# A change to a kernel

A Trainium2 kernel in Tile. Each change is traced through the code before it is run; then its result is given, and at the end why.

## The inputs

From the reference program:

~~~python
D_MODEL = 2048
BATCH = 1
SEQ = 256
DEPTH = 1
DEC_BATCH = 8
DEC_SEQ = 8
PAST_LEN = 2048
PAGE_SIZE = 128
MIX_WIDTH = D_MODEL
LRU_WIDTH = MIX_WIDTH // 2
LRU_BLOCKS = 8
LRU_BLOCK = LRU_WIDTH // LRU_BLOCKS
CONV_WIDTH = 4
LRU_C = 8.0
RWKV_WIDTH = MIX_WIDTH - LRU_WIDTH
RWKV_HEAD = 64
RWKV_HEADS = RWKV_WIDTH // RWKV_HEAD
DECAY_LORA = 64
A_LORA = 64
G_LORA = 160
SHIFT_WIDTH = 3 * RWKV_WIDTH + DECAY_LORA + A_LORA + G_LORA
P_TOTAL = 2 * LRU_WIDTH + SHIFT_WIDTH
RWKV_SPLITS = [RWKV_WIDTH, 2 * RWKV_WIDTH, 3 * RWKV_WIDTH,
               3 * RWKV_WIDTH + DECAY_LORA, 3 * RWKV_WIDTH + DECAY_LORA + A_LORA]
DECAY_SCALE = math.exp(-0.5)
N_MEM = 256
X_HEADS = 4
X_HEAD_DIM = D_MODEL // X_HEADS
D_FF = 4 * D_MODEL
LN_EPS = 1e-5
GN_EPS = 64e-5
ALPHA = (2 * DEPTH) ** 0.25
BETA = (8 * DEPTH) ** -0.25
kernel_name = "hymba_rglru_rwkv7_memxattn_step"
~~~

The reference program's inputs, by name, type and shape:

~~~text
x_prompt: float32 [1, 256, 2048]
x_sample: float32 [8, 8, 2048]
mem_prompt: float32 [1, 256, 2048]
cache_mem_k: float32 [1, 8, 256, 4, 512]
cache_mem_v: float32 [1, 8, 256, 4, 512]
state_lru_h: float32 [1, 8, 1024]
state_lru_conv: float32 [1, 8, 3, 1024]
state_rwkv_S: float32 [1, 8, 16, 64, 64]
state_rwkv_shift: float32 [1, 8, 3360]
w_in: float32 [1, 2048, 5408]
lru_conv_w: float32 [1, 4, 1024]
lru_conv_b: float32 [1, 1024]
lru_wa: float32 [1, 8, 128, 128]
lru_ba: float32 [1, 1024]
lru_wx: float32 [1, 8, 128, 128]
lru_bx: float32 [1, 1024]
lru_L: float32 [1, 1024]
rwkv_mu: float32 [1, 3360]
rwkv_w0: float32 [1, 1024]
rwkv_w_up: float32 [1, 64, 1024]
rwkv_a0: float32 [1, 1024]
rwkv_a_up: float32 [1, 64, 1024]
rwkv_g_up: float32 [1, 160, 1024]
rwkv_k_k: float32 [1, 1024]
rwkv_k_a: float32 [1, 1024]
rwkv_r_k: float32 [1, 16, 64]
rwkv_ln_w: float32 [1, 1024]
rwkv_ln_b: float32 [1, 1024]
w_out: float32 [1, 2048, 2048]
ln1_g: float32 [1, 2048]
ln1_b: float32 [1, 2048]
xa_wq: float32 [1, 2048, 2048]
xa_wk: float32 [1, 2048, 2048]
xa_wv: float32 [1, 2048, 2048]
xa_wo: float32 [1, 2048, 2048]
ln2_g: float32 [1, 2048]
ln2_b: float32 [1, 2048]
mlp_w1: float32 [1, 2048, 8192]
mlp_w2: float32 [1, 8192, 2048]
ln3_g: float32 [1, 2048]
ln3_b: float32 [1, 2048]
~~~

## The kernel

This version passes the check below. Parts that the changes do not touch are left out, as marked.

~~~python
import math
from contextlib import ExitStack
import numpy as np
import concourse.bass as bass
import concourse.tile as tile
from concourse import mybir
F32 = mybir.dt.float32
F32R = mybir.dt.float32r
AF = mybir.ActivationFunctionType
ALU = mybir.AluOpType
AX = mybir.AxisListType
PSUM = bass.MemoryType.PSUM
DRAM = bass.MemoryType.DRAM
D = 2048
NTOK = 320
NP = 256
KT = 16
HD = 64
NPAIR = 8
ALPHA = 2.0 ** 0.25
DECAY = math.exp(-0.5)
LN_EPS = 1e-5
GN_EPS = 64e-5
XSCALE = 512 ** -0.5
LRU_C = 8.0
T_CODE = [24, 25, 26]
WIN_TILES = []
# ... lines 28 to 30 left out
def _groups(n, first):
    g, m = [], 0
    while m < n:
        s = first if m == 0 else 1
        g.append((m, s))
        m += s
    return g
G_IN = _groups(len(WIN_TILES), 4)
G_SQ = _groups(16, 4)
G_V = [(0, 4), (4, 4), (8, 4), (12, 4)]
G_1 = _groups(16, 1)
G_WO = [(0, 4), (4, 2)] + [(m, 1) for m in range(6, 16)]
C_ID, C_BO, C_ONE, C_ML, C_MU = 0, 128, 256, 384, 384 + 320
C_BM = C_MU + 256
C_MB = C_BM + 8
C_N = C_MB + 64
def _const_block():
# ... lines 48 to 54 left out
    same = (t[:, None] // 8 == t[None, :] // 8).astype(np.float32)
# ... lines 56 to 58 left out
    c[:, C_ML:C_ML + 320] = np.tile(ml.reshape(64, 320), (2, 1))
    c[:, C_MU:C_MU + 256] = np.tile(mu.reshape(64, 256), (2, 1))
    c[:, C_BM:C_BM + 8] = (p[:, None] % 64 // 8 == np.arange(8)[None, :])
    off = (t[:, None] // 32 == t[None, :] // 32) & (t[:, None] // 16 > t[None, :] // 16)
    c[:, C_MB:C_MB + 64] = np.tile(off, (2, 1))
    return c
VEC = {}
# ... lines 66 to 72 left out
NVEC = _n
DER = {}
# ... lines 75 to 79 left out
NDER = _n
NTMP = 18
NPB = 3
MARGIN = 0.3
QUEUE = 0.7
NKV = 8
TB = 80
class Sched:
    def __init__(self):
        self.clock = 0.0
        self.free = {"V": 0.0, "A": 0.0, "G": 0.0}
        self.tasks = []
        self.cur = None
        self.poll = lambda: None
# ... lines 94 to 120 left out
    def pick(self, n, costs):
        t = self.clock if self.cur is None else max(self.clock, self.cur.t)
        return min(costs, key=lambda e: max(self.free[e], t) + costs[e][0] + costs[e][1] * n)
    def dma(self, t=2.5):
        if self.cur is not None:
            self.cur.t = max(self.clock, self.cur.t) + t
    def add(self, gen, name=None, after=0.0, eng=None):
        self.tasks.append(Task(gen, name, self.clock + after, eng is None, eng))
    def run(self, gen, name=None):
        task = Task(gen, name, self.clock)
        self.tasks.append(task)
        self.step(task)
    def alive(self, name):
        return any(t.name == name for t in self.tasks)
    def step(self, task):
        prev, self.cur = self.cur, task
        task.t = max(task.t, self.clock)
        try:
            x = next(task.gen)
            task.pe = x == PE
            task.eng = x if x in self.free else None
            if isinstance(x, float):
                task.t = max(task.t, self.clock) + x
        except StopIteration:
            self.tasks.remove(task)
        self.cur = prev
# ... lines 147 to 164 left out
    def drain(self, upto=None, until=None):
        while self.tasks and (upto is None or self.alive(upto)) and not (until and until()):
            t = min(self.tasks, key=lambda t: t.t)
            if t.pe:
                self.clock = max(self.clock, t.t)
            self.step(t)
class Task:
    def __init__(self, gen, name, t, pe=True, eng=None):
        self.gen, self.name, self.t, self.pe, self.eng = gen, name, t, pe, eng
PE = "PE"
class Eng:
    def __init__(self, eng, e, sch):
        self._x = (eng, e, sch)
    def __getattr__(self, op):
        eng, e, sch = self._x
        f = getattr(eng, op)
        def call(*a, **k):
            r = f(*a, **k)
            sch.account(e, op, a, k)
            return r
        return call
class Stream:
    def __init__(self, nc, sch, A, tt, raw, hp, lp, srcs, ahead_load, ahead_conv):
        self.nc, self.sch, self.A, self.tt = nc, sch, A, tt
        self.raw, self.hp, self.lp = raw, hp, lp
        self.srcs = srcs
        self.al, self.ac = ahead_load, ahead_conv
        self.n_load = self.n_conv = 0
        self.r, self.c = {}, {}
        self.pend = []
        sch.poll = self.poll
    def poll(self, upto=None):
        while self.pend:
            k, t, h, l, when = self.pend[0]
            if when > self.sch.clock and (upto is None or k > upto):
                return
            self.pend.pop(0)
            cur, self.sch.cur = self.sch.cur, None
            self.tt(l, t, h.bitcast(F32), ALU.subtract)
            self.sch.cur = cur
    def load(self):
        k = self.n_load
        t = self.raw.tile([128, 1024], F32, name="wraw")
        self.nc.sync.dma_start(t, self.srcs[k])
        self.r[k] = t
        self.n_load += 1
    def conv(self):
        k = self.n_conv
        t = self.r.pop(k)
        h = self.hp.tile([128, 1024], F32R, name="wh")
        l = self.lp.tile([128, 1024], F32R, name="wl")
        cur, self.sch.cur = self.sch.cur, None
        self.A.copy(h, t)
        self.sch.cur = cur
        self.pend.append((k, t, h, l, self.sch.free["A"]))
        self.c[k] = (h, l)
        self.n_conv += 1
    def get(self, i):
        while self.n_load < min(len(self.srcs), i + 1 + self.al):
            self.load()
        while self.n_conv < min(self.n_load, i + 1 + min(i, self.ac)):
            self.conv()
        self.poll(i)
        return self.c.pop(i)
def body(ctx, tc, I, O):
    nc = tc.nc
    ctx.enter_context(tc.manual_schedule())
    sch = Sched()
    V, A, G, T = (Eng(e, n, sch) for e, n in ((nc.vector, "V"), (nc.scalar, "A"), (nc.gpsimd, "G"), (nc.tensor, "T")))
    mult, add, sub, mx = ALU.mult, ALU.add, ALU.subtract, ALU.max
    def cols(ap):
        n = 1
        for d in ap.shape[1:]:
            n *= d
        return n
    def copy(out, in_):
        if sch.pick(cols(out), {"V": (0.12, 1.06e-3), "A": (0.22, 0.75e-3)}) == "V":
            V.tensor_copy(out, in_)
        else:
            A.copy(out, in_)
    def tt(out, a, b, op):
        e = sch.pick(cols(out), {"V": (0.12, 1.06e-3), "G": (0.15, 2.1e-3)})
        (V if e == "V" else G).tensor_tensor(out, a, b, op=op)
    cst = ctx.enter_context(tc.tile_pool(name="cst", bufs=1))
    up = ctx.enter_context(tc.tile_pool(name="units", bufs=1))
    rawp = ctx.enter_context(tc.tile_pool(name="wraw", bufs=4))
    hp = ctx.enter_context(tc.tile_pool(name="wh", bufs=3))
    lp = ctx.enter_context(tc.tile_pool(name="wl", bufs=3))
    psp = ctx.enter_context(tc.tile_pool(name="ps", bufs=8, space=PSUM))
    drp = ctx.enter_context(tc.tile_pool(name="dr", bufs=1, space=DRAM))
    def ax():
        return psp.tile([128, 512], F32, name="ps")
    K = cst.tile([128, C_N], F32, name="K")
    W = cst.tile([128, NVEC], F32, name="W")
    E = cst.tile([128, NDER], F32, name="E")
    ident = K[:, C_ID:C_ID + 128]
    bones = K[:, C_BO:C_BO + 128]
    ones = K[:, C_ONE:C_ONE + 128]
    ML = K[:, C_ML:C_ML + 320].rearrange("p (c s) -> p c s", c=5)
    MU = K[:, C_MU:C_MU + 256].rearrange("p (c a t) -> p c a t", c=2, a=2)
    BM = K[:, C_BM:C_BM + 8]
    MB = K[:, C_MB:C_MB + 64]
    def vec(name, i, w=1):
        return W[:, VEC[name] + i:VEC[name] + i + w]
    def der(name, i=0, w=1):
        return E[:, DER[name] + i:DER[name] + i + w]
    sh_out = cst.tile([128, 27, 9], F32, name="sh_out")
    cv_out = cst.tile([128, 8, 9, 3], F32, name="cv_out")
    h_out = cst.tile([128, 8, 9], F32, name="h_out")
    srcs = []
    base = {}
    def reg(key, name, i0, n):
        base[key] = len(srcs)
        srcs.extend(I[name][i0 + i] for i in range(n))
# ... lines 279 to 290 left out
    def mm_piece(i, p, g, act, N, ps, after=None):
# ... lines 292 to 306 left out
    def mm_group(first, g, act, N, after=None):
        ps = [ax() for _ in range(g)]
        for p in range(2 * g):
            mm_piece(first + p, p, g, act, N, ps, after)
        return ps
    def linear(name, groups, act, N, epilogue, last=None):
        pos = base[name]
        for m0, g in groups:
            ps = mm_group(pos, g, act, N, last if (m0, g) == groups[-1] else None)
            pos += 2 * g
            for i in range(g):
                epilogue(m0 + i, ps[i])
    def unit(i, n=NTOK, dt=F32R):
        return up.tile([128, 4, n], dt, tag=f"u{i}", name=f"u{i}")
    class Act:
        def __init__(self, units, n=NTOK, prod=None):
            self.H = [None] * 4
            self.L = [None] * 4
            self.units, self.n, self.prod = units, n, prod
            self.made = 0
            self.ahead = 2
        def need(self, kt):
            if self.prod is not None:
                while self.made <= min(kt, KT - 1):
                    self.prod(self.made)
                    self.made += 1
        def _get(self, kt):
            q = kt // 4
            if self.H[q] is None:
                self.H[q] = self.units[2 * q](self.n)
                self.L[q] = self.units[2 * q + 1](self.n)
            return q, kt % 4
        def h(self, kt):
            q, r = self._get(kt)
            return self.H[q][:, r, :]
        def l(self, kt):
            q, r = self._get(kt)
            return self.L[q][:, r, :]
        def __call__(self, kt):
            return self.h(kt), self.l(kt)
        def put(self, kt, raw):
            h, l = self(kt)
            A.copy(h, raw)
            tt(l, raw, h.bitcast(F32), sub)
    U = [lambda n, i=i: unit(i, n) for i in range(12)]
    Yraw = [unit(8 + i, dt=F32) for i in range(4)]
    def yt(m):
        return Yraw[m // 4][:, m % 4, :]
# ... lines 355 to 371 left out
        V.tensor_scalar(t1, t0, 2.0, None, op0=add)
# ... lines 373 to 383 left out
        V.scalar_tensor_tensor(t3, t2, 2.0, t3, op0=mult, op1=add)
        V.tensor_scalar(der("sp8", 0, 8), t3, LRU_C, None, op0=mult)
        V.tensor_scalar(der("nsp8", 0, 8), t3, -LRU_C, None, op0=mult)
    mk = drp.tile([16, 128, NP], F32, name="mk")
    mv = drp.tile([128, 2, D], F32, name="mv")
    with ExitStack() as mx_ctx:
        tp = mx_ctx.enter_context(tc.tile_pool(name="tmp", bufs=NTMP))
        pp = mx_ctx.enter_context(tc.tile_pool(name="pair", bufs=NPB))
        p2 = mx_ctx.enter_context(tc.tile_pool(name="pair2", bufs=2))
        p1 = mx_ctx.enter_context(tc.tile_pool(name="one", bufs=1))
        def tmp(n=NTOK):
            return tp.tile([128, 352], F32, name="t")[:, :n]
        xr = {}
        def x_tile(kt):
            xr[kt] = t = tmp()
            nc.sync.dma_start(t, I["x"][kt // 2][:, kt % 2, :])
            if kt % 2 and st.n_load < 4:
                st.load()
            if kt == 7:
                nc.sync.dma_start(W, I["vecs"])
                nc.sync.dma_start(K, I["cst"])
        def x_prod(kt):
            while len(xr) < min(kt + 4, KT):
                x_tile(len(xr))
            X.put(kt, xr[kt])
            if kt == 12:
                sch.add(derive(), "der", 1.0)
        X = Act(U[0:8], prod=x_prod)
        x_tile(0)
        st.load()
        code = p1.tile([128, NTOK], F32, name="code")
        sg = p1.tile([128, 2, NTOK], F32, name="sg")
        d1 = p1.tile([128, NTOK], F32, name="d1")
        nc.gpsimd.memset(d1, 0.0)
        MS = 64 * 16 + 16
        bm = [drp.tile([45 * MS], F32, name=f"bm{i}") for i in range(2)]
        bx = [drp.tile([45 * MS], F32, name=f"bx{i}") for i in range(2)]
# ... lines 421 to 423 left out
        def blocks(t, h):
            return bass.AP(tensor=t.tensor, offset=t.offset + 4 * h * MS, ap=[[64, 64], [8 * MS, 5], [1, 64]])
        def diag(t):
            return bass.AP(tensor=t.tensor, offset=t.offset, ap=[[MS, 40], [64, 16], [1, 16]])
        def shifted(j, ps, out):
            ue = tmp(329)
# ... lines 430 to 434 left out
            dd = tmp(329)
            tt(dd[:, 0:328], ue[:, 0:328], ue[:, 1:329], sub)
            G.tensor_copy(sh_out[:, j, 0:1], ue[:, 256:257])
            G.tensor_copy(sh_out[:, j, 1:9], us[:, :, 8:9].rearrange("p b o -> p (b o)"))
# ... lines 439 to 443 left out
        def codes(i, ps):
            z = tmp()
            yield from shifted(24 + i, ps, z)
            yield
            if i == 0:
                A.activation(code[0:64], z[0:64], AF.Tanh)
                A.copy(code[64:128], z[64:128])
            else:
                o = sg[:, i - 1, :]
                A.activation(o, z, AF.Tanh, scale=0.5)
                yield
                V.tensor_scalar(o, o, 0.5, 0.5, op0=mult, op1=add)
        def starts(ap):
            return [ap[:, 0:NP].rearrange("p (c t) -> p c t", t=64)[:, :, 0],
                    ap[:, NP:NTOK].rearrange("p (b t) -> p b t", t=8)[:, :, 0]]
        def c5(ap):
            return ap.rearrange("p (c t) -> p c t", t=64)
        HS = (slice(0, 64), slice(64, 128))
        LW = {}
        def loras(p):
            LW[p] = p2.tile([128, 128], F32, name="lw")
            nc.sync.dma_start(LW[p], I["lora"][p, :, 0])
        def mm(o, a, b, start=True, stop=True):
            T.matmul(o, a, b, start=start, stop=stop, skip_group_check=True)
        def rwkv(p, zr, zk, zv):
            while sch.alive("codes"):
                yield 0.5
            lw = LW.pop(p)
            k2 = tmp()
            A.activation(k2, zk, AF.Square, scale=vec("kk", p))
            pw, pa = ax(), ax()
            T.matmul(pw[:, :NTOK], lw[0:64, :], code[0:64, :], start=True, stop=True)
# ... lines 476 to 480 left out
            A.activation(wi, th, AF.Exp, scale=0.5 * DECAY, bias=der("pdec"))
            ta, km = th, tmp()
            A.activation(ta, pa[:, :NTOK], AF.Tanh, scale=0.5, bias=der("a0h", p))
            A.activation(km, ta, AF.Identity, scale=der("ka2", p), bias=der("ka1", p))
            for a, b in zip(starts(d1), starts(w)):
                G.tensor_copy(a, b)
                G.memset(b, 0.0)
# ... lines 488 to 491 left out
            G.tensor_scalar(ta, ta, 0.5, 0.5, op0=mult, op1=add)
            V.tensor_mul(km, zk, km)
            rk = tmp()
            V.scalar_tensor_tensor(rk, zr, vec("rk", p), km, op0=mult, op1=mult)
            kk = k2
            V.tensor_scalar(kk, pn[:, :NTOK], 1e-24, None, op0=mx)
            yield PE
            pb = ax()
            T.matmul(pb[:, :NTOK], bones, rk, start=True, stop=True)
            A.activation(kk, kk, AF.Sqrt)
            yield
            bv = pp.tile([128, NTOK], F32, name="bv")
            V.tensor_mul(bv, zv, pb[:, :NTOK])
            P, Pi = rk, w
            V.tensor_tensor_scan(P, w, d1, 0.0, op0=mult, op1=add)
            V.reciprocal(kk, kk)
            V.scalar_tensor_tensor(kk, zk, vec("kk", p), kk, op0=mult, op1=mult)
            yield
            tt(wi, wi, kk, mult)
            tt(kk, kk, ta, mult)
            AR = pp.tile([128, 5, 2, 64], F32, name="AR")
            BK = p1.tile([128, 5, 2, 64], F32, name="BK")
            sch.cur.t -= 1.6
            V.reciprocal(Pi, P)
            V.tensor_mul(BK[:, :, 1, :], c5(km), c5(Pi))
            V.scalar_tensor_tensor(BK[:, :, 0, :], c5(kk), -1.0, c5(Pi), op0=mult, op1=mult)
            V.tensor_mul(AR[:, :, 0, :], c5(P), c5(wi))
            yield PE
            pm = ax()
            for c in range(5):
                for h in HS:
                    mm(pm[h, c * 64:c * 64 + 64], AR[h, c, 0, :], BK[h, c, 0, :])
            M1 = pp.tile([128, 5, 64], F32, name="M1")
            V.tensor_mul(M1, pm[:, :NTOK].rearrange("p (c s) -> p c s", c=5), ML)
            inv = {}
            sch.add(invert(p, M1, inv), ("inv", p), 1.5)
            tt(AR[:, :, 1, :], c5(P), c5(zr), mult)
            PT = pp.tile([128, 12], F32, name="PT")
            G.tensor_copy(PT[:, 0:4], c5(P)[:, 0:4, 63])
            G.tensor_copy(PT[:, 4:12], P[:, NP:NTOK].rearrange("p (b t) -> p b t", t=8)[:, :, 7])
            yield PE
            pt = ax()
            for c in range(4):
                for h in HS:
                    for a in range(2):
                        mm(pt[h, (c * 2 + a) * 64:(c * 2 + a) * 64 + 64], BK[h, c, a, :], ident[h, h])
            BT = pp.tile([128, 4, 2, 64], F32, name="BT")
            yield
            copy(BT, pt.rearrange("p (c a j) -> p c a j", c=4, a=2))
            yield PE
            pv = ax()
            for c in range(4):
                for h in HS:
                    mm(pv[h, c * 64:c * 64 + 64], zv[h, c * 64:c * 64 + 64], ident[h, h])
            VT = pp.tile([128, 4, 64], F32, name="VT")
            yield
            copy(VT, pv[:, :256].rearrange("p (c i) -> p c i", c=4))
            yield PE
            pn1 = ax()
            for c in range(4):
                for h in HS:
                    mm(pn1[h, c * 64:c * 64 + 64], BK[h, c, 0, :], AR[h, c, 1, :])
            N1 = pp.tile([128, 4, 64], F32, name="N1")
            yield
            V.tensor_mul(N1, pn1[:, :256].rearrange("p (c s) -> p c s", c=4),
                         MU[:, 0:1, 1, :].to_broadcast([128, 4, 64]))
            yield PE
            pk2 = ax()
            for c in range(4):
                for h in HS:
                    mm(pk2[h, c * 128:c * 128 + 128], BK[h, c, 1, :], AR[h, c, :, :])
            MN = pp.tile([128, 4, 2, 64], F32, name="MN")
            yield
            V.tensor_mul(MN, pk2.rearrange("p (c a t) -> p c a t", c=4, a=2),
                         MU[:, 0:1].to_broadcast([128, 4, 2, 64]))
            yield PE
            G4 = pp.tile([128, 2, 2, 64], F32, name="G4")
            B4 = pp.tile([128, 2, 64], F32, name="B4")
            UV = pp.tile([128, 2, 64], F32, name="UV")
            p4 = []
            for i, h in enumerate(HS):
                p4.append(ax())
                mm(p4[i][:, 0:128], BK[h, 4, :, :], AR[h, 4, :, :])
                mm(p4[i][:, 128:192], BK[h, 4, :, :], ident[h, h])
                mm(p4[i][64:128, 192:256], zv[h, 256:320], ident[h, h])
            yield
            for i in range(2):
                V.tensor_mul(G4[:, i], p4[i][:, 0:128].rearrange("p (a t) -> p a t", a=2), MU[:, 1])
                copy(B4[:, i], p4[i][:, 128:192])
                copy(UV[64:128, i], p4[i][64:128, 192:256])
            while sch.alive(("rwkv", p - 2)):
                yield 1.0
            lg = p2.tile([128, 2, 128], F32, name="lg")
            nc.sync.dma_start(lg, I["lora"][p, :, 1:3])
            S0 = p2.tile([128, 8, 64], F32, name="S0")
            nc.sync.dma_start(S0, I["S0"][p])
            while "XT" not in inv:
                yield 1.0
            XT = inv["XT"]
            smp = {}
            sch.add(sample(p, S0, AR, XT, G4, B4, UV, PT, smp), ("smp", p))
            yield PE
            po = ax()
            S = None
            for c in range(4):
                pr = ax()
                for h in HS:
                    if c:
                        mm(pr[h, 0:64], AR[h, c, 0, :], S[h, :], True, False)
                    mm(pr[h, 0:64], MN[h, c, 0, :], VT[h, c, :], not c, True)
                R = p2.tile([128, 64], F32, name="R")
                copy(R, pr[:, 0:64])
                if c:
                    ts_ = p2.tile([128, 64], F32, name="ts")
                    G.tensor_scalar(ts_, S, PT[:, c:c + 1], None, op0=mult)
                yield PE
                for h in HS:
                    mm(pr[h, 64:128], XT[h, c, :], R[h, :])
                Uc = p2.tile([128, 64], F32, name="U")
                copy(Uc, pr[:, 64:128])
                yield PE
                for h in HS:
                    mm(pr[h, 128:192], BT[h, c, 0, :], Uc[h, :], True, False)
                    mm(pr[h, 128:192], BT[h, c, 1, :], VT[h, c, :], False, True)
                Sn = p2.tile([128, 64], F32, name="S")
                if c:
                    V.scalar_tensor_tensor(Sn, pr[:, 128:192], PT[:, c:c + 1], ts_, op0=mult, op1=add)
                else:
                    V.tensor_scalar(Sn, pr[:, 128:192], PT[:, 0:1], None, op0=mult)
                for h in HS:
                    q = po[h, c * 64:c * 64 + 64]
                    if c:
                        mm(q, S[h, :], AR[h, c, 1, :], True, False)
                    mm(q, Uc[h, :], N1[h, c, :], not c, False)
                    mm(q, VT[h, c, :], MN[h, c, 1, :], False, True)
                S = Sn
# ... lines 628 to 630 left out
            A.copy(o[:, :NP], po[:, :NP])
            while "po" not in smp:
                yield 1.0
            A.copy(o[:, NP:NTOK], smp["po"][:, 0:64])
            yield PE
            pmn = ax()
# ... lines 637 to 649 left out
            yield
            tt(o, o, q, mult)
            G.tensor_scalar(o, o, vec("lnw", p), vec("lnb", p), op0=mult, op1=add)
            tt(o, o, bv, add)
            yield PE
            pg = ax()
            T.matmul(pg[:, :NTOK], lg[:, 0, :], sg[:, 0, :], start=True, stop=False)
            T.matmul(pg[:, :NTOK], lg[:, 1, :], sg[:, 1, :], start=False, stop=True)
            V.tensor_mul(yt(8 + p), o, pg[:, :NTOK])
        def invert(p, M1, res):
            b = p % 2
# ... lines 661 to 664 left out
            Mp = p1.tile([40, 16, 16], F32, name="Mp")
            Xp = p1.tile([40, 16, 16], F32, name="Xp")
            tt = p1.tile([40, 64], F32, name="tt")
# ... lines 668 to 670 left out
            Mb = p1.tile([128, 5, 64], F32, name="Mb")
# ... lines 672 to 686 left out
            Xn = p1.tile([128, 5, 64], F32, name="Xn")
# ... lines 688 to 690 left out
            XT = p2.tile([128, 5, 64], F32, name="XT")
# ... lines 692 to 694 left out
            Q = [slice(32 * g, 32 * g + 32) for g in range(4)]
            pz = ax()
            for c in range(5):
                for g in range(4):
                    k = 32 * (g % 2)
                    mm(pz[Q[g], c * 32:c * 32 + 32], Mb[Q[g], c, k:k + 32], XT[Q[g], c, k:k + 32])
            Z = p1.tile([128, 5, 32], F32, name="Z")
            copy(Z, pz[:, 0:160].rearrange("p (c s) -> p c s", c=5))
# ... lines 703 to 709 left out
            for g in range(4):
                k = 32 * (g % 2)
                V.tensor_add(XT[Q[g], :, k:k + 32], XT[Q[g], :, k:k + 32],
                             px[Q[g], 0:160].rearrange("p (c s) -> p c s", c=5))
            V.transpose(Xn.rearrange("p c s -> p (c s)"), XT.rearrange("p c s -> p (c s)"))
            yield PE
            pz = ax()
            for c in range(5):
                for g in (0, 2):
                    mm(pz[Q[g], c * 32:c * 32 + 32], M1[Q[g + 1], c, 0:32], XT[Q[g + 1], c, 32:64])
            Z = p1.tile([128, 5, 32], F32, name="Z")
            for g in (0, 2):
# ... lines 722 to 728 left out
            for g in (0, 2):
                copy(XT[Q[g], :, 32:64], px[Q[g], 0:160].rearrange("p (c s) -> p c s", c=5))
            yield
            res["XT"] = XT
        def sample(p, S0, AR, XT, G4, B4, UV, PT, res):
            lo = HS[1]
            RO = p1.tile([128, 2, 2, 64], F32, name="RO")
            ro = []
            for i, h in enumerate(HS):
                ro.append(ax())
                for b in range(8):
                    mm(ro[i][lo, b * 16:b * 16 + 16], S0[h, b, :], AR[h, 4, :, b * 8:b * 8 + 8])
            yield
            for i in range(2):
                copy(RO[lo, i].rearrange("p a (b t) -> p a b t", t=8),
                              ro[i][lo, 0:128].rearrange("p (b a t) -> p a b t", a=2, t=8))
            yield PE
            pr = ax()
            for i, h in enumerate(HS):
                mm(pr[h, 0:64], RO[lo, i, 0, :], ident[lo, lo], True, False)
                mm(pr[h, 0:64], G4[lo, i, 0, :], UV[lo, i, :], False, True)
            R = p1.tile([128, 64], F32, name="R4")
            copy(R, pr[:, 0:64])
            yield PE
            for i, h in enumerate(HS):
                pu = ax()
                mm(pu[0:64, 0:64], XT[h, 4, :], R[h, :])
                copy(UV[0:64, i], pu[0:64, 0:64])
            yield
            um = [p1.tile([128, 8, 64], F32, name=f"um{i}") for i in range(2)]
            for i in range(2):
                tt(um[i], UV[:, i:i + 1, :].to_broadcast([128, 8, 64]),
                                BM.unsqueeze(2).to_broadcast([128, 8, 64]), mult)
            sch.cur.t -= 2.0
            yield PE
            po = ax()
            for i, h in enumerate(HS):
                o = po[h, 0:64]
                mm(o, UV[:, i, :], G4[:, i, 1, :], True, False)
                mm(o, ident[lo, lo], RO[lo, i, 1, :], False, True)
            res["po"] = po
            yield 1.5
            yield PE
            pu = ax()
            for i, h in enumerate(HS):
                mm(pu[h, :], B4[:, i, :], um[i].rearrange("p b i -> p (b i)"))
            yield
            V.tensor_add(S0, S0, pu.rearrange("p (b i) -> p b i", b=8))
            yield
            tt(S0, S0, PT[:, 4:12].unsqueeze(2).to_broadcast([128, 8, 64]), mult)
            nc.gpsimd.dma_start(O["Ss"][p], S0)
        lru = {}
        def lru_load(i):
            if i < 8:
                lru["w", i] = p2.tile([128, 2, 128], F32, name="lruw")
                nc.sync.dma_start(lru["w", i], I["lru_w"][i])
        def lru_task(i, ue):
# ... lines 786 to 814 left out
            A.activation(a, r, AF.Exp, scale=der("nsp8", i))
            A.activation(ta, r, AF.Tanh, scale=der("sp8", i))
            A.activation(r, a, AF.Square)
            yield
            V.scalar_tensor_tensor(r, r, 1.0, ta, op0=add, op1=mult)
            yield
            A.activation(r, r, AF.Sqrt, scale=0.25)
            yield
            tt(r, r, ti, mult)
            a0 = a[:, NP:NTOK].rearrange("p (b t) -> p b t", t=8)[:, :, 0]
            r0 = r[:, NP:NTOK].rearrange("p (b t) -> p b t", t=8)[:, :, 0]
            t8 = p1.tile([128, 8], F32, name="t8")
            tt(t8, a0, vec("h0", 8 * i, 8), mult)
            tt(r0, r0, t8, add)
            G.memset(a0, 0.0)
            yield
            h = ta
            V.tensor_tensor_scan(h, a, r, 0.0, op0=mult, op1=add)
            nc.gpsimd.tensor_copy(h_out[:, i, 0:1], h[:, 255:256])
            nc.gpsimd.tensor_copy(h_out[:, i, 1:9], h[:, NP:NTOK].rearrange("p (b t) -> p b t", t=8)[:, :, 7])
            while ("u", i) not in lru:
                yield 1.0
            u = lru.pop(("u", i))
# ... lines 838 to 841 left out
            G.tensor_scalar(q, q, 0.044715, 1.0, op0=mult, op1=add)
            tt(q, q, u, mult)
            yield
            A.activation(q, q, AF.Tanh, scale=math.sqrt(2.0 / math.pi))
# ... lines 846 to 849 left out
        def on_win(m, ps):
            kind, i = WIN_TILES[m]
            if m == 3:
                sch.drain("der")
            if kind == "c":
                sch.run(codes(i, ps), "codes")
            elif kind in "rkv":
                t = tmp()
                g = shifted({"r": 0, "k": 8, "v": 16}[kind] + i, ps, t)
                if m < 4:
                    sch.run(g, "codes")
                else:
                    for _ in g:
                        pass
                z[kind, i] = t
                if kind == "v":
                    sch.drain(("rwkv", i - NPB))
                    sch.add(rwkv(i, z.pop(("r", i)), z.pop(("k", i)), z.pop(("v", i))), ("rwkv", i), 2.0)
                elif kind == "r":
                    loras(i)
            elif kind == "x":
                ue = tmp(347)
                us = ue[:, 259:347].rearrange("p (b t) -> p b t", t=11)
                A.copy(ue[:, 3:259], ps[:, :NP])
                A.copy(us[:, :, 3:11], ps[:, NP:NTOK].rearrange("p (b t) -> p b t", t=8))
                G.memset(ue[:, 0:3], 0.0)
                G.tensor_copy(us[:, :, 0:3], vec("cv", 24 * i, 24).rearrange("p (b t) -> p b t", t=3))
                sch.drain(("lru", i - 1))
                sch.add(lru_task(i, ue), ("lru", i), 1.0)
            else:
                u = tmp()
                A.copy(u, ps[:, :NTOK])
                lru["u", i] = u
        lru_load(0)
        def mem_prod(kt):
            t = tmp(NP)
            nc.sync.dma_start(t, I["mem"][kt // 4][:, kt % 4, :])
            Mm.put(kt, t)
        Mm = Act(U[0:8], NP, prod=mem_prod)
        linear("w_in", G_IN, X, NTOK, on_win, lambda kt: Mm.need(kt) if kt % 4 == 3 and kt < 15 else None)
        def on_k(m, ps):
            t = tmp(NP)
            A.copy(t, ps[:, :NP])
            nc.gpsimd.dma_start(mk[m], t)
            nc.gpsimd.dma_start(O["mem_k"][m], t)
# ... lines 895 to 902 left out
    def v_group(g, first, pool):
# ... lines 904 to 915 left out
        for m in range(2):
            t = pool.tile([128, 2, 256], F32, name=("pr", "prs", "prT", "prTs")[2 * (g % 2) + m])
# ... lines 918 to 921 left out
    class Norm:
        def __init__(self, pool, gname, bname, dt):
            self.d = dt
            self.s1 = pool.tile([128, NTOK], F32, name="s1", bufs=1)
            self.s2 = pool.tile([128, NTOK], F32, name="s2", bufs=1)
            self.cb = pool.tile([128, NTOK], F32, name="cb", bufs=1)
            self.pool, self.gn, self.bn = pool, gname, bname
            self.begun = False
        def at(self, m):
            return self.d[m // 4][:, m % 4, :]
        def sums(self, p, x, start):
            for j in range(4):
                T.matmul(p[32 * j:32 * j + 32, 0:TB], ones[:, 0:32], x[:, TB * j:TB * j + TB], start=start,
                         stop=not start, skip_group_check=True)
        def seen(self, m):
# ... lines 937 to 953 left out
            q = self.pool.tile([128, NTOK], F32, name="sq", bufs=2)
# ... lines 955 to 967 left out
        def add(self, m):
            sch.run(self.seen(m), self.gn if m < KT - 1 else None)
        def last(self, f):
            def g():
                while not self.begun:
                    yield 0.3
                yield "V"
                f(self.at(KT - 1))
            sch.add(g(), self.gn)
        def spread(self, x):
            o = ax()
            for j in range(4):
                T.matmul(o[:, TB * j:TB * j + TB], K[:, C_ML + 128 * j:C_ML + 128 * j + 128], x,
                         start=True, stop=True, skip_group_check=True)
            return o[:, :NTOK]
        def finish(self):
            mean, var, rs = (self.cb[:, TB * i:TB * i + TB] for i in range(3))
            A.activation(mean, self.p1[:, 0:TB], AF.Copy, scale=1.0 / D)
            V.tensor_tensor(var, mean, mean, op=mult)
            V.scalar_tensor_tensor(var, self.p2[:, 0:TB], 1.0 / D, var, op0=mult, op1=sub)
            yield PE
            self.mean = self.spread(mean)
            A.activation(rs, var, AF.Sqrt, bias=der("eps"))
            V.reciprocal(rs, rs)
            yield PE
            self.rstd = self.spread(rs)
        def out(self, m, pool=False):
            d = self.at(m)
            if m == 0:
# ... lines 997 to 1008 left out
        def make(m):
            while sch.alive(name):
                yield 0.3
            d = nm.at(m)
            V.tensor_sub(d, d, nm.mean)
            V.tensor_mul(d, d, nm.rstd)
            yield "A"
            A.activation(d, d, AF.Identity, scale=vec(nm.gn, m), bias=vec(nm.bn, m))
            A.copy(Xa.h(m), d)
            yield "G"
            G.tensor_tensor(Xa.l(m), d, Xa.h(m).bitcast(F32), op=sub)
        for m in range(KT):
            sch.add(make(m), (name, m), sch.free["V"] - sch.clock, "V")
    def dtiles():
        return [unit(8 + i, dt=F32) for i in range(4)]
    rp = ctx.enter_context(tc.tile_pool(name="runits", bufs=1, reuse_waits="tile"))
    RU = [lambda n, i=i: rp.tile([128, 4, n], F32R, tag=f"r{i}", name=f"r{i}") for i in range(8)]
    with ExitStack() as c:
        wp = c.enter_context(tc.tile_pool(name="n1", bufs=2, reuse_waits="tile"))
        sp = c.enter_context(tc.tile_pool(name="soft", bufs=1, reuse_waits="tile"))
        cp = c.enter_context(tc.tile_pool(name="cache", bufs=NKV, reuse_waits="tile"))
        Y = Act(RU, prod=lambda kt: Y.put(kt, yt(kt)))
        def ahead(act):
            for kt in range(KT):
                act.need(kt)
                sch.cur.t = min(sch.free["A"], sch.free["V"])
                yield
        xres = {}
        def res_load(k):
            xres[k] = wp.tile([128, NTOK], F32, name="rs")
            nc.gpsimd.dma_start(xres[k], I["x"][k // 2][:, k % 2, :])
# ... lines 1040 to 1046 left out
        def fill(upto):
            while len(ring) < min(upto, len(order)) and (len(ring) < NKV or len(ring) - NKV in spent):
                h, w, b = order[len(ring)]
                t = cp.tile([128, 1024], F32, name="kv")
# ... lines 1051 to 1059 left out
        def release(h, w, b0=-1, b1=-1):
            spent.update(range(18 * h + 9 * w + 1 + b0, 18 * h + 9 * w + 2 + b1))
            fill(len(order))
        def prefetch():
            for n in range(NKV):
                fill(n + 1)
                yield 8.0
        sch.add(prefetch(), None, 4.0)
        n1 = Norm(wp, "g1", "b1", dtiles())
        def on_out(m, ps):
            if m < KT - 1:
                V.scalar_tensor_tensor(n1.at(m), xres[m], ALPHA, ps[:, :NTOK], op0=mult, op1=add)
            else:
                V.tensor_add(n1.at(m), n1.at(m), ps[:, :NTOK])
            n1.add(m)
            if m == KT - 2:
                n1.last(lambda d: V.scalar_tensor_tensor(d, xres[m + 1], ALPHA, n1.cb, op0=mult, op1=sub))
            if m + 2 < KT:
                res_load(m + 2)
# ... lines 1079 to 1085 left out
        def softmax(ps, pr, nm):
            mxt = sp.tile([128, 8], F32, name=nm)
# ... lines 1088 to 1099 left out
        def loaded(i):
            while len(ring) <= i or ready[i] > sch.clock:
                yield 0.5
        def split_keys(h):
            yield from loaded(18 * h)
            yield "A"
            kh, kl = (x[:, :1024].rearrange("p (a t) -> p a t", a=4) for x in KV[:2])
            kt_ = ring[18 * h]
            A.copy(kh, kt_)
            yield
            tt(kl, kt_, kh.bitcast(F32), sub)
            release(h, 0)
        def attend_prompt(h, q):
# ... lines 1113 to 1132 left out
            pr = sp.tile([128, 2, 256], F32, name="pr")
# ... lines 1134 to 1147 left out
            prT = sp.tile([128, 2, 256], F32R, name="prT")
            A.copy(prT, pt.rearrange("p (m t) -> p m t", m=2))
            yield
            prL = sp.tile([128, 2, 256], F32R, name="pr")
# ... lines 1152 to 1169 left out
        def attend_sample(h, q):
# ... lines 1171 to 1181 left out
            pr = sp.tile([128, 2, 256], F32, name="prs")
# ... lines 1183 to 1190 left out
            prT = sp.tile([128, 2, 256], F32, name="prTs")
            A.copy(prT, pt.rearrange("p (m t) -> p m t", m=2))
            yield PE
            for g2 in range(2):
# ... lines 1195 to 1201 left out
                av = sp.tile([128, 512], F32, name="av", bufs=1)
# ... lines 1203 to 1217 left out
        KV = []
        def on_q(m, ps):
# ... lines 1220 to 1224 left out
            qp = sp.tile([128, NP], F32R, name="qp", bufs=6)
            qs = sp.tile([128, NTOK - NP], F32, name="qs", bufs=6)
# ... lines 1227 to 1236 left out
        def at_need(kt):
            if kt == 12:
                sch.drain()
        At.prod = at_need
        n2 = Norm(wp, "g2", "b2", dtiles())
        def residual(d, m, x, op):
            V.scalar_tensor_tensor(d, X1.h(m).bitcast(F32), ALPHA, x, op0=mult, op1=op)
            V.scalar_tensor_tensor(d, X1.l(m).bitcast(F32), ALPHA, d, op0=mult, op1=add)
        def on_wo(m, ps):
            if m < KT - 1:
                residual(n2.at(m), m, ps[:, :NTOK], add)
            else:
                V.tensor_add(n2.at(m), n2.at(m), ps[:, :NTOK])
            n2.add(m)
            if m == KT - 2:
                n2.last(lambda d: residual(d, m + 1, n2.cb, sub))
# ... lines 1253 to 1265 left out
    with ExitStack() as c:
        hb = c.enter_context(tc.tile_pool(name="hid", bufs=1, reuse_waits="tile"))
        wp = c.enter_context(tc.tile_pool(name="n3", bufs=2, reuse_waits="tile"))
        HU = [lambda n, i=i: hb.tile([128, 4, n], F32R, name=f"h{i}") for i in range(8)]
        n3 = None
        for ch in range(4):
            H = Act(U[0:8] if ch % 2 == 0 else HU)
            def hidden(m, ps):
                r = wp.tile([128, NTOK], F32, name="r1", bufs=4)
                A.activation(r, ps[:, :NTOK], AF.Relu)
                yield "G"
                G.tensor_tensor(r, r, r, op=mult)
                yield "A"
                A.copy(H.h(m), r)
                yield "V"
                V.tensor_sub(H.l(m), r, H.h(m).bitcast(F32))
            def on_1(m, ps):
                sch.run(hidden(m, ps), ("h", m))
            H.prod = lambda kt: sch.drain(("h", kt))
            H.ahead = 0
            def on_2(m, ps):
                a = n3.at(m)
                p = ps[:, :NTOK]
                if ch == 0:
                    t = wp.tile([128, NTOK], F32, name="rs")
# ... lines 1291 to 1306 left out
def _pieces(w, groups):
    out = []
    for m0, g in groups:
        s = w[:, m0 * 128:(m0 + g) * 128].reshape(2 * g, 8 // g, 128, g * 128)
        out.append(s.transpose(0, 2, 1, 3).reshape(2 * g, 128, 1024))
    return np.concatenate(out, 0)
def _cols(v):
    return np.ascontiguousarray(v.reshape(-1, 128).T)
# ... lines 1315 to 1325 left out
    tiles = {"x": 0, "g": 1024, "r": base, "k": base + 1024, "v": base + 2048}
# ... lines 1327 to 1336 left out
    lo = np.zeros((8, 128, 3, 128), f)
# ... lines 1338 to 1355 left out
    def put(name, x):
        v[:, VEC[name]:VEC[name] + x.shape[1]] = x
# ... lines 1358 to 1372 left out
_OUTS = {"y": (16, 128, NTOK), "mem_k": (16, 128, NP), "mem_v": (128, 2, D), "lru_h": (128, 8, 9),
# ... lines 1374 to 1387 left out
def kernel(**inputs):
    import concourse.bacc as _bacc
    from concourse.bass_utils import run_bass_kernel_spmd as _run
    arrays = _layout({k: np.asarray(v) for k, v in inputs.items()})
    nc = _bacc.Bacc("TRN2", target_bir_lowering=False, num_devices=1)
    I = {k: nc.dram_tensor("in_" + k, x.shape, mybir.dt.from_np(x.dtype), kind="ExternalInput").ap()
         for k, x in arrays.items()}
    O = {k: nc.dram_tensor("out_" + k, s, F32, kind="ExternalOutput").ap() for k, s in _OUTS.items()}
    with tile.TileContext(nc) as tc, ExitStack() as ctx:
        body(ctx, tc, I, O)
    r = _run(nc, [{"in_" + k: x for k, x in arrays.items()}], core_ids=[0])
    return _unlayout({k: r.results[0]["out_" + k] for k in _OUTS})
~~~

## The check

Each version is built for the chip and then run in the instruction-level simulator with its race detector on. The run must end, and the outputs must be finite and agree with the reference within bounds. A version can fail by a data race, a semaphore race, a deadlock, NaN or inf, wrong values, a read of memory that it has not written, or a refusal by the build. The simulator fills memory that was never written with NaN and refuses most reads of bytes that still belong to an earlier tile. Tile gives a tile its slot at its first write; tiles of one tag take their slots in the order in which the code first writes them, while other ready work may be reordered; a deadlock over slots is found when the kernel is built.

## Change 1, to the kernel above

~~~diff
--- before.py
+++ after.py
@@ -411,6 +411,8 @@
         X = Act(U[0:8], prod=x_prod)
         x_tile(0)
         st.load()
+        for kt in range(1, 4):
+            x_tile(kt)
         code = p1.tile([128, NTOK], F32, name="code")
         sg = p1.tile([128, 2, NTOK], F32, name="sg")
         d1 = p1.tile([128, NTOK], F32, name="d1")
@@ -459,7 +461,9 @@
         def c5(ap):
             return ap.rearrange("p (c t) -> p c t", t=64)
         HS = (slice(0, 64), slice(64, 128))
+        LO = HS[1]
         LW = {}
+        bk_used = set()
         def loras(p):
             LW[p] = p2.tile([128, 128], F32, name="lw")
             nc.sync.dma_start(LW[p], I["lora"][p, :, 0])
@@ -510,6 +514,8 @@
             tt(wi, wi, kk, mult)
             tt(kk, kk, ta, mult)
             AR = pp.tile([128, 5, 2, 64], F32, name="AR")
+            while p and p - 1 not in bk_used:
+                yield 0.5
             BK = p1.tile([128, 5, 2, 64], F32, name="BK")
             sch.cur.t -= 1.6
             V.reciprocal(Pi, P)
@@ -529,45 +535,35 @@
             PT = pp.tile([128, 12], F32, name="PT")
             G.tensor_copy(PT[:, 0:4], c5(P)[:, 0:4, 63])
             G.tensor_copy(PT[:, 4:12], P[:, NP:NTOK].rearrange("p (b t) -> p b t", t=8)[:, :, 7])
-            yield PE
+            while sch.alive(("rwkv", p - 2)):
+                yield 1.0
+            yield PE
+            BT = p2.tile([128, 4, 128], F32, name="BT")
+            UV = p2.tile([128, 4, 2, 64], F32, name="UV")
+            GM = p2.tile([128, 2, 4, 2, 64], F32, name="GM")
             pt = ax()
             for c in range(4):
-                for h in HS:
-                    for a in range(2):
-                        mm(pt[h, (c * 2 + a) * 64:(c * 2 + a) * 64 + 64], BK[h, c, a, :], ident[h, h])
-            BT = pp.tile([128, 4, 2, 64], F32, name="BT")
-            yield
-            copy(BT, pt.rearrange("p (c a j) -> p c a j", c=4, a=2))
+                mm(pt[:, c * 128:c * 128 + 128], BK[:, c].rearrange("p a s -> p (a s)"), ident)
+            yield
+            copy(BT, pt.rearrange("p (c x) -> p c x", c=4))
             yield PE
             pv = ax()
             for c in range(4):
-                for h in HS:
-                    mm(pv[h, c * 64:c * 64 + 64], zv[h, c * 64:c * 64 + 64], ident[h, h])
-            VT = pp.tile([128, 4, 64], F32, name="VT")
-            yield
-            copy(VT, pv[:, :256].rearrange("p (c i) -> p c i", c=4))
-            yield PE
-            pn1 = ax()
-            for c in range(4):
-                for h in HS:
-                    mm(pn1[h, c * 64:c * 64 + 64], BK[h, c, 0, :], AR[h, c, 1, :])
-            N1 = pp.tile([128, 4, 64], F32, name="N1")
-            yield
-            V.tensor_mul(N1, pn1[:, :256].rearrange("p (c s) -> p c s", c=4),
-                         MU[:, 0:1, 1, :].to_broadcast([128, 4, 64]))
-            yield PE
-            pk2 = ax()
-            for c in range(4):
-                for h in HS:
-                    mm(pk2[h, c * 128:c * 128 + 128], BK[h, c, 1, :], AR[h, c, :, :])
-            MN = pp.tile([128, 4, 2, 64], F32, name="MN")
-            yield
-            V.tensor_mul(MN, pk2.rearrange("p (c a t) -> p c a t", c=4, a=2),
-                         MU[:, 0:1].to_broadcast([128, 4, 2, 64]))
+                mm(pv[LO, c * 128:c * 128 + 128], zv[:, c * 64:c * 64 + 64], ident)
+            yield
+            copy(UV[LO], pv[LO].rearrange("p (c h i) -> p c h i", c=4, h=2))
+            for i, h in enumerate(HS):
+                yield PE
+                pg = ax()
+                for c in range(4):
+                    mm(pg[:, c * 128:c * 128 + 128], BK[h, c].rearrange("p a s -> p (a s)"), AR[h, c, :, :])
+                yield
+                V.tensor_mul(GM[:, i], pg.rearrange("p (c a t) -> p c a t", c=4, a=2),
+                             MU[:, 0:1].to_broadcast([128, 4, 2, 64]))
             yield PE
             G4 = pp.tile([128, 2, 2, 64], F32, name="G4")
             B4 = pp.tile([128, 2, 64], F32, name="B4")
-            UV = pp.tile([128, 2, 64], F32, name="UV")
+            UV4 = pp.tile([128, 2, 64], F32, name="UV4")
             p4 = []
             for i, h in enumerate(HS):
                 p4.append(ax())
@@ -578,9 +574,8 @@
             for i in range(2):
                 V.tensor_mul(G4[:, i], p4[i][:, 0:128].rearrange("p (a t) -> p a t", a=2), MU[:, 1])
                 copy(B4[:, i], p4[i][:, 128:192])
-                copy(UV[64:128, i], p4[i][64:128, 192:256])
-            while sch.alive(("rwkv", p - 2)):
-                yield 1.0
+                copy(UV4[LO, i], p4[i][LO, 192:256])
+            bk_used.add(p)
             lg = p2.tile([128, 2, 128], F32, name="lg")
             nc.sync.dma_start(lg, I["lora"][p, :, 1:3])
             S0 = p2.tile([128, 8, 64], F32, name="S0")
@@ -589,41 +584,38 @@
                 yield 1.0
             XT = inv["XT"]
             smp = {}
-            sch.add(sample(p, S0, AR, XT, G4, B4, UV, PT, smp), ("smp", p))
+            sch.add(sample(p, S0, AR, XT, G4, B4, UV4, PT, smp), ("smp", p))
             yield PE
             po = ax()
             S = None
             for c in range(4):
                 pr = ax()
-                for h in HS:
+                for i, h in enumerate(HS):
                     if c:
                         mm(pr[h, 0:64], AR[h, c, 0, :], S[h, :], True, False)
-                    mm(pr[h, 0:64], MN[h, c, 0, :], VT[h, c, :], not c, True)
+                    mm(pr[h, 0:64], GM[LO, i, c, 0, :], UV[LO, c, i, :], not c, True)
                 R = p2.tile([128, 64], F32, name="R")
                 copy(R, pr[:, 0:64])
                 if c:
                     ts_ = p2.tile([128, 64], F32, name="ts")
                     G.tensor_scalar(ts_, S, PT[:, c:c + 1], None, op0=mult)
                 yield PE
-                for h in HS:
-                    mm(pr[h, 64:128], XT[h, c, :], R[h, :])
-                Uc = p2.tile([128, 64], F32, name="U")
-                copy(Uc, pr[:, 64:128])
+                for i, h in enumerate(HS):
+                    mm(pr[0:64, 64 + 64 * i:128 + 64 * i], XT[h, c, :], R[h, :])
+                copy(UV[0:64, c], pr[0:64, 64:192].rearrange("p (h i) -> p h i", h=2))
                 yield PE
-                for h in HS:
-                    mm(pr[h, 128:192], BT[h, c, 0, :], Uc[h, :], True, False)
-                    mm(pr[h, 128:192], BT[h, c, 1, :], VT[h, c, :], False, True)
+                for i, h in enumerate(HS):
+                    mm(pr[h, 192:256], BT[:, c, 64 * i:64 * i + 64], UV[:, c, i, :])
                 Sn = p2.tile([128, 64], F32, name="S")
                 if c:
-                    V.scalar_tensor_tensor(Sn, pr[:, 128:192], PT[:, c:c + 1], ts_, op0=mult, op1=add)
+                    V.scalar_tensor_tensor(Sn, pr[:, 192:256], PT[:, c:c + 1], ts_, op0=mult, op1=add)
                 else:
-                    V.tensor_scalar(Sn, pr[:, 128:192], PT[:, 0:1], None, op0=mult)
-                for h in HS:
+                    V.tensor_scalar(Sn, pr[:, 192:256], PT[:, 0:1], None, op0=mult)
+                for i, h in enumerate(HS):
                     q = po[h, c * 64:c * 64 + 64]
                     if c:
                         mm(q, S[h, :], AR[h, c, 1, :], True, False)
-                    mm(q, Uc[h, :], N1[h, c, :], not c, False)
-                    mm(q, VT[h, c, :], MN[h, c, 1, :], False, True)
+                    mm(q, UV[:, c, i, :], GM[:, i, c, 1, :], not c, True)
                 S = Sn
                 yield PE
             nc.gpsimd.dma_start(O["Sp"][p], S)
@@ -731,7 +723,7 @@
             yield
             res["XT"] = XT
         def sample(p, S0, AR, XT, G4, B4, UV, PT, res):
-            lo = HS[1]
+            lo = LO
             RO = p1.tile([128, 2, 2, 64], F32, name="RO")
             ro = []
             for i, h in enumerate(HS):
@@ -849,7 +841,7 @@
         z = {}
         def on_win(m, ps):
             kind, i = WIN_TILES[m]
-            if m == 3:
+            if m == 4:
                 sch.drain("der")
             if kind == "c":
                 sch.run(codes(i, ps), "codes")
~~~

### Trace

1. The diff, hunk by hunk.
 - Setup: `x_tile(1..3)` run right after `st.load()`. Touches tag `t` and `wraw`.
 - `LO = HS[1]`, and a Python set `bk_used`.
 - A gate before `BK`: `while p and p - 1 not in bk_used`.
 - The wait on `("rwkv", p - 2)` moves up. `BT`, `UV`, `GM` become `p2` tiles (two slots). `VT`, `N1`, `MN` go. `pt`, `pv`, `pg` are filled by wider matmuls.
 - The sample operand is renamed `UV4`, and `bk_used.add(p)` follows its copies.
 - The chunk loop uses stacked K=128 operands. Bank `pr` now has columns 0:64, 64:192 and 192:256.
 - `lo = LO` in `sample`. `drain("der")` moves from m==3 to m==4.

2. Prefetch. The old first `x_prod(0)` ran `x_tile` until `len(xr)` was 4, so tiles 1 to 3 were already made then. Now they come earlier, right after `st.load()`. `st.load()` runs at kt=0 (explicit), 1 and 3, giving `n_load` = 3 against four `wraw` slots. The later trips start from kt=4, and `st.n_load < 4` still bounds them. This closes.

3. Does m==3 need `der` ready? The branch `if m < 4: sch.run(g, "codes")` runs a token-shift generator there, the same generator that codes m=0 to 2 run before the drain in either version. Lines of `shifted` and `derive` are left out. The visible uses of `der` are in `rwkv` and `lru_task`. An `rwkv` needs r, k and v tiles, so with three code tiles in front it is added at m=5 or later, after the m==4 drain. For `rwkv` this closes. The entries of WIN_TILES are left out, so an `lru_task` is not placed exactly.

4. Can the gates wait on each other? For p=0 the BK gate is skipped. For p=3, it waits until 2 is in `bk_used`; task 2 waits for `rwkv 0` to end; task 0 waits only on its own `inv` and `smp`. Every edge points to a lower p, and `bk_used.add(p)` stands before the `XT` wait. No cycle. The gate also places the first write of `BK` p after all reads of `BK` p-1, the last being the two `p4` groups, so one slot suffices.

5. `p2` slots. `BT`, `UV`, `GM` of p are first written after `rwkv p-2` is gone, and all their readers are inside `rwkv`. `sample` receives `UV4` from `pp`. Two slots are enough. `zv` is held longer, through the moved wait, on tag `t` with 18 slots; the full count needs left-out lines, so it stays a small doubt.

6. Space per partition. Removed from `pp`: BT 2048, VT 1024, N1 1024, MN 2048 = 6144, times 3 = 18432 bytes; and `U` 256 times 2 = 512. Added to `p2`: BT 2048, UV 2048, GM 4096 = 8192, times 2 = 16384. Net 2560 bytes fewer.

7. Algebra. `BK[:, c]` against `ident` gives `pt` as [(a s), (h j)], so `BT[:, c, 64*i:...]` is K=128, M=64. `pv[LO]` gives [s, (h i)], and its copy fills `UV[LO]`. `pg` gives [(a s), (a t)] per head; `GM[0:64, i, c, 1]` is the old `N1` and `GM[LO, i, c, 0]` the old `MN` first half. `UV[0:64, c]` is copied before `BT` times `UV` reads it. Each of `pt`, `pv` and `pg` fills 4*128 fp32 = 2048 bytes, one bank. Values and initialisation hold.

8. Row tiles in the chunk loop. A matmul's row tile comes from the start partition of its SBUF operands, its column tile from the start partition of its output. The Trainium skill's PSUM page states that two TensorE writes from different row tiles of one tiling mode into one bank × quadrant collide: an error at 4 or more fp32 columns, and software must keep them apart. The dependency tracking serializes engine pairs on a bank, but two TensorE instructions get only queue order, which does not suffice across row tiles.

9. The old loop: `mm(pr[h, 64:128], XT[h, c, :], R[h, :])`. Head 0 is row tile 0 into quadrants 0 and 1; head 1 is row tile 64 into quadrants 2 and 3. The quadrants are disjoint.

10. The new loop, p=0, c=0: `mm(pr[0:64, 64 + 64 * i:128 + 64 * i], XT[h, c, :], R[h, :])`.
 - i=0: operands on partitions 0:64, output partitions 0:64, columns 64:128.
 - i=1: operands on partitions 64:128, output partitions 0:64, columns 128:192.
 Both write bank `pr`, quadrants 0 and 1, from row groups that do not overlap. Both need the same copy into `R` and are issued back to back. Is there a wait between them? None: no `yield`, no other engine's instruction, and no read of one's result by the other. The TensorE page of the Trainium skill shows matmuls on distinct row groups running together, starting about 4 ns apart, while 64 columns last far longer. In-order completion does not separate their writes.

11. The existing code is consistent with this rule: `sample` takes a fresh `pu = ax()` for each head when both outputs land on partitions 0:64, and `ro` and `p4` also have a bank per head. The new line gives up that separation.

12. A second place, from c=1: `mm(pr[h, 0:64], AR[h, c, 0, :], S[h, :], True, False)` followed by `mm(pr[h, 0:64], GM[LO, i, c, 0, :], UV[LO, c, i, :], not c, True)`. For head 0 the first is row tile 0, the second row tile 64, both into partitions 0:64, columns 0:64: the same bytes, accumulating. For head 1 both are row tile 64, which is safe. Trips c=1, 2 and 3 repeat this.

13. Is c=0 safe for that line? Only `GM[LO]` runs, row tile 64, into disjoint output quadrants per head. That closes. The pair `S[h]` then `UV[:, c, i]` into `po`: the second spans all 128 rows, so its row groups overlap the first's and they cannot run side by side. `BT` with `UV` is also K=128. `pt`, `pv` and `pg` have one row tile per bank: K=128 for the first two, `h` for each `pg`, which is freshly taken per head.

14. Forecast: gates, slots, space and arithmetic hold on the printed lines. The `XT` pair in the first chunk of the first head pair puts two unordered TensorE writes from different row tiles into one bank × quadrant, on every trip; the `AR`/`GM` pair follows at c=1. The expected failure is a PSUM bank conflict, reported as a race, ahead of the small doubt over `t` slots.

Verdict before the run: it fails with a data race (chance of passing: 13 in 100).

### Result

The version failed with a data race.

~~~text
PsumBankConflict: PSUM bank conflict (core 0): PE WRITE(ps_1625) and the earlier PE WRITE(ps_1625) both use PSUM bank 4, partitions 0-31, and nothing orders them: the earlier instruction is PE instruction #838 and engine PE is only synchronized with PE instructions through #808. PSUM collision: two Tensor Engine matmuls from different row tiles (stationary operands at SBUF partitions 0 and 64, tiling mode 64x64) write the same PSUM bank quadrant (partitions 0-63 and 0-63) without ordering. The PE array runs different row tiles of one tiling mode concurrently; on trn2 this is NRT error 1004 (PSUM_COLLISION) at 4 or more fp32 columns per matmul and silently wrong sums at 1-2 columns.
Prior Instruction I-1671 :  PE Matmult wait:S[Activation_49]>=108 out=[dt.float32@ps_1625_set+64:[[512, 64], [1, 64]]] in=[dt.float32@R_1628_set:[[64, 64], [1, 64]], dt.float32@XT_1307_set:[[320, 64], [1, 64]]] start_tensor_calc=True stop_tensor_calc=True tile_size=(64, 64) tile_position=(0, 0)  update:S[PE_49]++1
Current Instruction I-1672 :  PE Matmult wait:S[Activation_49]>=109 out=[dt.float32@ps_1625_set+128:[[512, 64], [1, 64]]] in=[dt.float32@R_1628_set+4096:[[64, 64], [1, 64]], dt.float32@XT_1307_set+20480:[[320, 64], [1, 64]]] start_tensor_calc=True stop_tensor_calc=True tile_size=(64, 64) tile_position=(64, 0)  update:S[PE_49]++1
~~~

## Trying a fix

Step 10 found it: I-1671 and I-1672 are the `XT` pair, stationary operands at SBUF partitions 0 and 64, columns +64 and +128 of `ps_1625`, bank 4. Step 12's `AR`/`GM` pair shares the slip. Both need all-row matmuls, with zeros masking the unused half.

~~~diff
--- before.py
+++ after.py
@@ -541,4 +541,5 @@
             BT = p2.tile([128, 4, 128], F32, name="BT")
             UV = p2.tile([128, 4, 2, 64], F32, name="UV")
+            G.memset(UV[0:64], 0.0)
             GM = p2.tile([128, 2, 4, 2, 64], F32, name="GM")
             pt = ax()
@@ -594,13 +595,14 @@
                     if c:
                         mm(pr[h, 0:64], AR[h, c, 0, :], S[h, :], True, False)
-                    mm(pr[h, 0:64], GM[LO, i, c, 0, :], UV[LO, c, i, :], not c, True)
-                R = p2.tile([128, 64], F32, name="R")
-                copy(R, pr[:, 0:64])
+                    mm(pr[h, 0:64], GM[:, i, c, 0, :], UV[:, c, i, :], not c, True)
+                R = p2.tile([128, 2, 64], F32, name="R")
+                G.memset(R, 0.0)
+                for i, h in enumerate(HS):
+                    copy(R[h, i], pr[h, 0:64])
                 if c:
                     ts_ = p2.tile([128, 64], F32, name="ts")
                     G.tensor_scalar(ts_, S, PT[:, c:c + 1], None, op0=mult)
                 yield PE
-                for i, h in enumerate(HS):
-                    mm(pr[0:64, 64 + 64 * i:128 + 64 * i], XT[h, c, :], R[h, :])
+                mm(pr[0:64, 64:192], XT[:, c, :], R.rearrange("p h i -> p (h i)"))
                 copy(UV[0:64, c], pr[0:64, 64:192].rearrange("p (h i) -> p h i", h=2))
                 yield PE
~~~

One `XT` matmul over 128 rows replaces the pair; the zeros in `R` keep the heads apart. `GM` also spans 128 rows, and `UV[0:64, c]` is zero until its copy. No PSUM bank is added; `R` grows 512 bytes over two slots, within the 2560 saved. `sample` already mixes 128-row and 64-row matmuls in one bank. Remaining risks are an unseen fault in slots of `t` or `ps`, or in the left-out lines. Chance of passing: 80 in 100.

The patched version passed the check.

The run confirms the patch as a whole, in simulation and not on a chip. It cures the fault: one 128-row matmul replaces the `XT` pair, and `GM` spans all rows. It gives up separate 64-row matmuls there and adds zero fills. "Both need all-row matmuls" is too strong: separate banks or quadrants would also serve the `XT` pair. The `AR`/`GM` hunk was not tested alone. No further place shows on the printed lines.

## Why change 1 failed

The Trainium skill's PSUM page gives the rule: two matmuls from different row tiles of one tiling mode may not write one bank × quadrant unordered. Before the change, `pr[h, 64:128]` kept the heads on separate quadrants. A chip would raise error 1004, reported there for four or more columns. The AWS guide quoted there is stricter than the measured quadrant case and forbids different row tiles to access one bank at the same time, whichever quadrants they use.

The trace in hindsight. The forecast was right, and step 10 decided it with the exact pair. Step 10's "Is there a wait between them? None" is false as worded: I-1672 has its own wait, `S[Activation_49]>=109` after 108; that wait does not order the earlier matmul. Step 4's "waits only on its own `inv` and `smp`" is false: `rwkv` also begins with `while sch.alive("codes")`; harmless here. Step 12's `AR`/`GM` accumulation pair is a likely second fault from c=1, never run by itself, since the first error came at c=0 and the patch mends both. Step 3's "The visible uses of `der` are in `rwkv` and `lru_task`" is false: `finish` in `Norm` also reads `der("eps")`; it runs after the input projection, so this is harmless. The rest of step 3 rested on left-out WIN_TILES, `shifted` and `derive`. The patched version passes in simulation with the prefetch, the gates and the moved drain untouched, so the doubts about them and about the `t` slots did not come true.

To carry over. When matmuls from different row tiles of one tiling mode, such as 64-row operands at partitions 0 and 64, write the same quadrant of one bank, list row tile, tiling mode, bank and quadrant for each matmul and look for an order between them; TensorE queue order is not enough.
